# Position of the probability-times-value product in the TensorE step of the pipelined attention stage

A Trainium2 kernel in raw Bass, reviewed for correctness before it was run.

## The reference

~~~python
import math
import jax, jax.numpy as jnp
from jax import lax
import numpy as np
D_MODEL = 1024
BATCH = 1
SEQ = 256
DEPTH = 2
DEC_BATCH = 1
DEC_SEQ = 1024
PAST_LEN = 256
GRID_W = 64
N_HEADS = 16
HEAD_DIM = D_MODEL // N_HEADS
WIN_H = 8
WIN_W = 16
Q_BW = WIN_W
KEY_BW = 2 * WIN_W
CTX_QBLOCK = 128
D_FF = ((8 * D_MODEL // 3 + 255) // 256) * 256
N_BANDS = 16
PE_DIM = 1 + 2 * N_BANDS
FILT_W = 64
MOD_SHIFT = 0.05
DECAY_MIN = math.log(1e2) / 1.5
DECAY_MAX = math.log(1e2) / 0.3
N_HY = (DEPTH + 1) // 2
N_NA = DEPTH // 2
ALPHA = (2 * DEPTH) ** 0.25
BETA = (8 * DEPTH) ** -0.25
LN_EPS = 1e-5
kernel_name = "hyena_natten_deepnorm_dit_step"
def layer_norm(x, g, b):
    xf = x.astype(jnp.float32)
    mu = jnp.mean(xf, axis=-1, keepdims=True)
    var = jnp.mean(jnp.square(xf - mu), axis=-1, keepdims=True)
    return ((xf - mu) * lax.rsqrt(var + LN_EPS) * g + b).astype(x.dtype)
def ada_params(cvec, w, b):
    m = (jax.nn.silu(cvec) @ w + b)[:, None, :]
    return jnp.split(m, 6, axis=-1)
def centred_conv3(z, w, b):
    zp = jnp.pad(z, ((0, 0), (1, 1), (0, 0)))
    return zp[:, :-2] * w[0] + zp[:, 1:-1] * w[1] + zp[:, 2:] * w[2] + b
def hyena_filters(L, pe_w1, pe_b1, pe_w2, pe_b2, pe_w3, sin_freq, decay):
    t = jnp.linspace(0.0, 1.0, L, dtype=jnp.float32)[:, None]
    w = (2.0 * math.pi / L) * jnp.arange(L, dtype=jnp.float32)[:, None]
    bands = jnp.linspace(1e-4, N_BANDS - 1, N_BANDS, dtype=jnp.float32)[None, :]
    feats = jnp.concatenate([t, jnp.cos(bands * w), jnp.sin(bands * w)], axis=-1)
    hdn = jnp.sin(sin_freq[0] * (feats @ pe_w1 + pe_b1))
    hdn = jnp.sin(sin_freq[1] * (hdn @ pe_w2 + pe_b2))
    k = (hdn @ pe_w3).astype(jnp.float32) * (jnp.exp(-t * jnp.abs(decay)) + MOD_SHIFT)
    return k[:, :D_MODEL], k[:, D_MODEL:]
def bidir_long_conv(v, k_fwd, k_bwd, bias):
    L = v.shape[1]
    k_circ = jnp.concatenate([k_fwd, jnp.zeros((1, D_MODEL), jnp.float32), k_bwd[:0:-1]], axis=0)
    kf = jnp.fft.rfft(k_circ, axis=0)
    vf = jnp.fft.rfft(v.astype(jnp.float32), n=2 * L, axis=1)
    y = jnp.fft.irfft(vf * kf[None], n=2 * L, axis=1)[:, :L]
    return (y + v.astype(jnp.float32) * bias).astype(v.dtype)
def hyena_mixer(u, w_in, sconv_w, sconv_b, k_fwd, k_bwd, bias, w_out):
    z = centred_conv3(u @ w_in, sconv_w, sconv_b)
    x0, x1, v = jnp.split(z, 3, axis=-1)
    y = bidir_long_conv(v * x1, k_fwd, k_bwd, bias) * x0
    return y @ w_out
def split_heads(qkv):
    B, L, _ = qkv.shape
    qkv = qkv.reshape(B, L, 3, N_HEADS, HEAD_DIM).transpose(2, 0, 3, 1, 4)
    return qkv[0], qkv[1], qkv[2]
def merge_heads(o):
    B, H, L, d = o.shape
    return o.transpose(0, 2, 1, 3).reshape(B, L, H * d)
def na_context(h, w_qkv, w_out):
    B, S, _ = h.shape
    q, k, v = split_heads(h @ w_qkv)
    nb = S // CTX_QBLOCK
    qb = jnp.moveaxis(q.reshape(B, N_HEADS, nb, CTX_QBLOCK, HEAD_DIM), 2, 0) * HEAD_DIM ** -0.5
    def attend(qblk):
        s = jnp.einsum('bhqd,bhkd->bhqk', qblk, k).astype(jnp.float32)
        p = jax.nn.softmax(s, axis=-1).astype(v.dtype)
        return jnp.einsum('bhqk,bhkd->bhqd', p, v)
    o = jnp.moveaxis(lax.map(attend, qb), 0, 2).reshape(B, N_HEADS, S, HEAD_DIM)
    return merge_heads(o) @ w_out, k, v
def na_latent(h, k_ctx, v_ctx, w_qkv, rpb, w_out):
    B, L, _ = h.shape
    rows = L // GRID_W
    kh = min(WIN_H, rows)
    nj = GRID_W // Q_BW
    nk = kh * KEY_BW
    q, k, v = split_heads(h @ w_qkv)
    r = np.arange(rows)
    row0 = np.clip(r - kh // 2, 0, rows - kh)
    key_rows = row0[:, None] + np.arange(kh)[None, :]
    j = np.arange(nj)
    band0 = np.clip(j * Q_BW - WIN_W // 2, 0, GRID_W - KEY_BW)
    key_cols = band0[:, None] + np.arange(KEY_BW)[None, :]
    idx = (key_rows[:, None, :, None] * GRID_W + key_cols[None, :, None, :]).reshape(rows, nj, nk)
    kg = k[:, :, idx]
    vg = v[:, :, idx]
    qb = q.reshape(B, N_HEADS, rows, nj, Q_BW, HEAD_DIM) * HEAD_DIM ** -0.5
    q_cols = j[:, None] * Q_BW + np.arange(Q_BW)[None, :]
    win0 = np.clip(q_cols - WIN_W // 2, 0, GRID_W - WIN_W)
    kc = key_cols[:, None, :]
    col_ok = (kc >= win0[..., None]) & (kc < win0[..., None] + WIN_W)
    valid = np.broadcast_to(col_ok[:, :, None, :], (nj, Q_BW, kh, KEY_BW)).reshape(nj, Q_BW, nk)
    dr_i = (key_rows - r[:, None] + WIN_H - 1)[:, None, None, :, None]
    dc_i = np.clip(kc - q_cols[:, :, None] + WIN_W - 1, 0, 2 * WIN_W - 2)[None, :, :, None, :]
    bias = rpb[:, dr_i, dc_i].reshape(N_HEADS, rows, nj, Q_BW, nk).astype(jnp.float32)
    s_loc = jnp.einsum('bhrjqd,bhrjkd->bhrjqk', qb, kg).astype(jnp.float32) + bias[None]
    s_loc = jnp.where(valid, s_loc, -jnp.inf)
    s_ctx = jnp.einsum('bhrjqd,bhkd->bhrjqk', qb, k_ctx).astype(jnp.float32)
    p = jax.nn.softmax(jnp.concatenate([s_loc, s_ctx], axis=-1), axis=-1).astype(v.dtype)
    o = (jnp.einsum('bhrjqk,bhrjkd->bhrjqd', p[..., :nk], vg)
         + jnp.einsum('bhrjqk,bhkd->bhrjqd', p[..., nk:], v_ctx))
    o = o.reshape(B, N_HEADS, L, HEAD_DIM)
    return merge_heads(o) @ w_out
def swiglu(h, w_in, w_out):
    g, u = jnp.split(h @ w_in, 2, axis=-1)
    return (jax.nn.silu(g) * u) @ w_out
def setup_inputs(seed: int = 0) -> dict:
    key = jax.random.key(seed)
    ks = iter(jax.random.split(key, 40))
    f32 = jnp.float32
    def nrm(shape, scale):
        return jax.random.normal(next(ks), shape, f32) * scale
    D = D_MODEL
    return {
        "x_prompt": nrm((BATCH, SEQ, D), 1.0),
        "x_sample": nrm((DEC_BATCH, DEC_SEQ, D), 1.0),
        "cache_k": nrm((DEC_BATCH, N_NA, N_HEADS, PAST_LEN, HEAD_DIM), 1.0),
        "cache_v": nrm((DEC_BATCH, N_NA, N_HEADS, PAST_LEN, HEAD_DIM), 1.0),
        "c": nrm((DEC_BATCH, D), 1.0),
        "c_ctx": nrm((D,), 1.0),
        "ada_w": nrm((DEPTH, D, 6 * D), 0.5 * D ** -0.5),
        "ada_b": nrm((DEPTH, 6 * D), 0.02),
        "ln1_g": 1.0 + nrm((DEPTH, D), 0.02),
        "ln1_b": nrm((DEPTH, D), 0.02),
        "ln2_g": 1.0 + nrm((DEPTH, D), 0.02),
        "ln2_b": nrm((DEPTH, D), 0.02),
        "ffn_w_in": nrm((DEPTH, D, 2 * D_FF), D ** -0.5),
        "ffn_w_out": nrm((DEPTH, D_FF, D), BETA * D_FF ** -0.5),
        "hy_w_in": nrm((N_HY, D, 3 * D), D ** -0.5),
        "hy_sconv_w": nrm((N_HY, 3, 3 * D), 3 ** -0.5),
        "hy_sconv_b": nrm((N_HY, 3 * D), 0.02),
        "hy_pe_w1": nrm((N_HY, PE_DIM, FILT_W), PE_DIM ** -0.5),
        "hy_pe_b1": nrm((N_HY, FILT_W), 0.02),
        "hy_pe_w2": nrm((N_HY, FILT_W, FILT_W), FILT_W ** -0.5),
        "hy_pe_b2": nrm((N_HY, FILT_W), 0.02),
        "hy_pe_w3": nrm((N_HY, FILT_W, 2 * D), FILT_W ** -0.5),
        "hy_sin_freq": 1.0 + nrm((N_HY, 2, FILT_W), 0.1),
        "hy_decay": jax.random.uniform(next(ks), (N_HY, 2 * D), f32, DECAY_MIN, DECAY_MAX),
        "hy_bias": nrm((N_HY, D), 1.0),
        "hy_w_out": nrm((N_HY, D, D), BETA * D ** -0.5),
        "na_w_qkv": nrm((N_NA, D, 3 * D), D ** -0.5),
        "na_rpb": nrm((N_NA, N_HEADS, 2 * WIN_H - 1, 2 * WIN_W - 1), 0.1),
        "na_w_out": nrm((N_NA, D, D), BETA * D ** -0.5),
    }
def reference(x_prompt, x_sample, cache_k, cache_v, c, c_ctx, ada_w, ada_b, ln1_g, ln1_b, ln2_g, ln2_b,
              ffn_w_in, ffn_w_out, hy_w_in, hy_sconv_w, hy_sconv_b, hy_pe_w1, hy_pe_b1, hy_pe_w2, hy_pe_b2,
              hy_pe_w3, hy_sin_freq, hy_decay, hy_bias, hy_w_out, na_w_qkv, na_rpb, na_w_out):
    xp, xs = x_prompt, x_sample
    new_k, new_v = [], []
    for i in range(DEPTH):
        sh1_p, sc1_p, g1_p, sh2_p, sc2_p, g2_p = ada_params(c_ctx[None, :], ada_w[i], ada_b[i])
        sh1_s, sc1_s, g1_s, sh2_s, sc2_s, g2_s = ada_params(c, ada_w[i], ada_b[i])
        hp = xp * (1.0 + sc1_p) + sh1_p
        hs = xs * (1.0 + sc1_s) + sh1_s
        j = i // 2
        if i % 2 == 0:
            filt = (hy_pe_w1[j], hy_pe_b1[j], hy_pe_w2[j], hy_pe_b2[j], hy_pe_w3[j], hy_sin_freq[j], hy_decay[j])
            kf_p, kb_p = hyena_filters(xp.shape[1], *filt)
            kf_s, kb_s = hyena_filters(xs.shape[1], *filt)
            op = hyena_mixer(hp, hy_w_in[j], hy_sconv_w[j], hy_sconv_b[j], kf_p, kb_p, hy_bias[j], hy_w_out[j])
            os_ = hyena_mixer(hs, hy_w_in[j], hy_sconv_w[j], hy_sconv_b[j], kf_s, kb_s, hy_bias[j], hy_w_out[j])
        else:
            op, k_ctx, v_ctx = na_context(hp, na_w_qkv[j], na_w_out[j])
            new_k.append(k_ctx)
            new_v.append(v_ctx)
            os_ = na_latent(hs, cache_k[:, j], cache_v[:, j], na_w_qkv[j], na_rpb[j], na_w_out[j])
        xp = layer_norm(ALPHA * xp + g1_p * op, ln1_g[i], ln1_b[i])
        xs = layer_norm(ALPHA * xs + g1_s * os_, ln1_g[i], ln1_b[i])
        fp = swiglu(xp * (1.0 + sc2_p) + sh2_p, ffn_w_in[i], ffn_w_out[i])
        fs = swiglu(xs * (1.0 + sc2_s) + sh2_s, ffn_w_in[i], ffn_w_out[i])
        xp = layer_norm(ALPHA * xp + g2_p * fp, ln2_g[i], ln2_b[i])
        xs = layer_norm(ALPHA * xs + g2_s * fs, ln2_g[i], ln2_b[i])
    new_k_arr = jnp.stack(new_k, axis=1)
    new_v_arr = jnp.stack(new_v, axis=1)
    return (xp, xs, new_k_arr, new_v_arr)
_drawn_inputs = setup_inputs
def setup_inputs(seed=0):
    import zlib
    import numpy as np
    out = dict(_drawn_inputs(seed))
    spreads = {}
    factors = {'cache_k': 8.0, 'cache_v': 7.547, 'na_rpb': 64.0}
    for name, (base, spread) in spreads.items():
        noise = np.random.default_rng([zlib.crc32(name.encode()), seed]).standard_normal(out[name].shape)
        drawn = base * np.exp(spread * noise) if base else spread * noise
        out[name] = __import__('jax').numpy.asarray(drawn.astype(out[name].dtype))
    for name, factor in factors.items():
        out[name] = (out[name] * factor).astype(out[name].dtype)
    return out
~~~

## The kernel before

This version passed the check below.

Parts that the change does not touch are left out, as marked.

~~~python
import concourse.bass as bass
from concourse import mybir
from contextlib import ExitStack
import math
import numpy as np
F32 = mybir.dt.float32
F32R = mybir.dt.float32r
BF16 = mybir.dt.bfloat16
ALU = mybir.AluOpType
ACT = mybir.ActivationFunctionType
AX = mybir.AxisListType
D = 1024
KT = D // 128
LS, LP = 1024, 256
TOK = LS + LP
CHUNKS = ((0, 512), (512, 1024), (1024, TOK))
PARTS = ((0, LS), (LS, TOK))
DFF = 2816
FC = DFF // 256
NH, HD = 16, 64
GW = 64
ALPHA = (2 * 2) ** 0.25
EPS = 1e-5
FILT, PE_DIM = 64, 33
TWO_PI_HI = 6.28125
TWO_PI_LO = 2 * math.pi - TWO_PI_HI
MAGIC = 12582912.0
MASKED = -1e30
RPB_H, RPB_W = 23, 63
BANDS = (0, 8, 24, 32)
BIAS_X = (16, 8, 8, 0)
BIAS_T = (0, 1, 1, 2)
SH1, SC1, G1, SH2, SC2, G2 = range(6)
E_FILT, E_IN, E_FWD, E_INV, E_OUT, E_FFN, E_QKV = 20, 24, 9, 24, 8, 6 * FC, 24
def hyena_natten_step(nc, t):
    ctx = ExitStack()
    with ctx:
        names = [0]
        def sb(name, shape, dt=F32, where=ctx):
            names[0] += 1
            return where.enter_context(nc.sbuf_tensor(f"{name}_{names[0]}", shape, dt))
        def sem(name, where=ctx):
            names[0] += 1
            if where is ctx:
                return ctx.enter_context(nc.semaphore(f"{name}_{names[0]}"))
            handle = nc.alloc_semaphore(f"{name}_{names[0]}")
# ... lines 47 to 74 left out
        def dram(name, shape):
            return nc.dram_tensor(name, shape, F32).ap()
# ... lines 77 to 104 left out
        def products(pe, c, blocks, chunks, start=True, stop=True):
            for b, (blk, xh, xl, out) in enumerate(blocks):
                for term, (w, x) in enumerate(((wh, xh), (wh, xl), (wl, xh))):
                    for c0, c1 in chunks:
                        last = pe.matmul(out[:, c0:c1], w[:, c % 2, blk * 128:blk * 128 + 128], x[:, c0:c1],
                                         start=start and b == 0 and term == 0,
                                         stop=stop and b == len(blocks) - 1 and term == 2)
            return last
        def wsrc(w):
# ... lines 114 to 120 left out
        with stage() as st:
# ... lines 122 to 129 left out
            ps_mlp = st.enter_context(nc.psum_tensor("ps_mlp", [128, 1536], F32))
# ... lines 131 to 194 left out
        with stage() as st:
# ... lines 196 to 205 left out
            ps = [st.enter_context(nc.psum_tensor(f"ps_f{b}", [128, 512], F32)) for b in range(8)]
# ... lines 207 to 346 left out
        with stage() as st:
# ... lines 348 to 357 left out
            def _(dve):
                modulation(dve, coef, 0, SC1, SH1, None)
                for k in range(KT + 1):
                    if k < KT:
# ... lines 362 to 367 left out
                        ins.then_inc(xm_ok, 1)
                    if k % 2 == 0 and k:
                        dve.wait_ge(xm_ok, k)
                        dve.wait_ge(xh_ok, k)
# ... lines 372 to 392 left out
        with stage() as st:
# ... lines 394 to 396 left out
            pg = [st.enter_context(nc.psum_tensor(f"ps_in{g}", [128, 1536], F32)) for g in range(2)]
            pt = st.enter_context(nc.psum_tensor("ps_tr", [128, 512], F32))
            pa = st.enter_context(nc.psum_tensor("ps_ad", [128, 512], F32))
# ... lines 400 to 404 left out
            TR = ((0, 4, pt), (4, 8, pt), (8, 10, pa))
# ... lines 406 to 510 left out
            def _(pe):
# ... lines 512 to 528 left out
                with pe.Fori(0, 4) as i:
                    for cc in range(2):
                        for role in range(3):
# ... lines 532 to 537 left out
                            for k in range(KT):
                                if role == 2 and k == 7:
                                    pe.wait_ge(fold, i * 2 + (cc + 1))
                                    pe.wait_ge(tl_ok, 1 + i * 6 + (3 * cc - 1))
# ... lines 542 to 553 left out
        with stage() as st:
# ... lines 555 to 557 left out
            pf = [st.enter_context(nc.psum_tensor(f"ps_fw{g}", [128, 2048], F32)) for g in range(2)]
# ... lines 559 to 648 left out
        with stage() as st:
# ... lines 650 to 654 left out
            pi = [st.enter_context(nc.psum_tensor(f"ps_iv{g}", [128, 1536], F32)) for g in range(2)]
# ... lines 656 to 689 left out
            def _(pool):
                split_lo(pool, e0)
                split_lo(pool, e0 + 1)
                def step(c, i):
                    for j in range(3):
                        n = 3 * c + j + 2
                        split_lo(pool, e0 + n, i, 6, 512 if n < E_INV and n % 3 == 2 else 1024)
                rounds(step, pool)
            @block.scalar
            def _(act):
# ... lines 700 to 707 left out
                def step(c, i):
                    for j in range(3):
                        n = 3 * c + j + 2
                        split_hi(act, e0 + n, i, 6, 512 if n < E_INV and n % 3 == 2 else 1024)
                        act.wait_ge(w_used, at(e0 + 3 * c + j + 1, i, 6))
                        if j == 1:
# ... lines 714 to 769 left out
        def stage_out(layer, e0, xt, s1, s2):
            with stage() as st:
                sq = sb("sq", [128, 2, TOK], F32, st)
                pg = [st.enter_context(nc.psum_tensor(f"ps_out{layer}{g}", [128, 1536], F32)) for g in range(2)]
# ... lines 774 to 831 left out
        def stage_norm(layer, ln, xt, s1, s2, then):
            with stage() as st:
# ... lines 834 to 837 left out
                pm = st.enter_context(nc.psum_tensor(f"ps_mean{layer}{ln}", [128, 1536], F32))
                pv = st.enter_context(nc.psum_tensor(f"ps_sq{layer}{ln}", [128, 1536], F32))
# ... lines 840 to 844 left out
                if groups:
                    awr = sb("ada_raw2", [128, 2, 4, 512], F32, st)
                    row = sb("ada_row", [2, 512], F32, st)
                    pa = st.enter_context(nc.psum_tensor(f"ps_ar{ln}", [128, 512], F32))
                    pt = st.enter_context(nc.psum_tensor(f"ps_at{ln}", [128, 512], F32))
# ... lines 850 to 866 left out
                def _(pe):
# ... lines 868 to 877 left out
                    for g in range(groups):
                        if g:
                            pe.wait_ge(row_ok, g)
                        for half in range(2):
                            pe.wait_ge(a_in[half], 16 * g + 16)
                            for k in range(4):
                                last = pe.matmul(pa[0:2, :], silc[:, 4 * half + k, :], awr[:, half, k, :],
                                                 start=half == 0 and k == 0, stop=half == 1 and k == 3)
                            last.then_inc(pe_a, 1)
                        if g:
# ... lines 888 to 919 left out
                def _(dve):
# ... lines 921 to 934 left out
                    for k in range(KT + 1):
                        if k < KT:
# ... lines 937 to 940 left out
                            dve.tensor_tensor(xn[:, k % 2, :], xn[:, k % 2, :], rstd[:, :], ALU.mult).then_inc(xn_ok, 1)
                        if k >= 1 and then != "end":
                            if k >= 3:
                                dve.wait_ge(xl_ok, k - 2)
# ... lines 945 to 964 left out
        def stage_ffn(layer, e0, xt, s1, s2, last_stage):
            with stage() as st:
# ... lines 967 to 970 left out
                pg = [st.enter_context(nc.psum_tensor(f"ps_ff{layer}{g}", [128, 1536], F32)) for g in range(2)]
# ... lines 972 to 982 left out
                def _(sp):
                    def load(n, e, r):
                        for j in range(n):
                            if last_stage and r is None and e + 2 + j >= e0 + E_FFN:
                                continue
                            load_entry(sp, e + 2 + j, wsrc(at(e + 2 + j - wsh, r, 12)), r, 12)
                    rounds(lambda i, e, r: load(4, e, r), lambda i, e, r: load(2, e, r), sp)
                @block.scalar
                def _(act):
                    def step_in(i, e, r):
                        for k in range(2):
                            act.wait_ge(w_used, at(e + 2 * k + 1, r, 12))
                            if not (r is None and k == 0):
                                act.wait_ge(gated, at(2 * i + k, r, 4))
                            act.activation(sg[:, :], pg[0][:, 0:TOK], ACT.Silu).then_inc(silu, 1)
# ... lines 998 to 1001 left out
                    def step_out(i, e, r):
# ... lines 1003 to 1005 left out
                        else:
                            for m in range(8):
# ... lines 1008 to 1010 left out
                                act.activation((sg, hf)[m % 2][:, :], xt[:, m, :], ACT.Square).then_inc(sq_ok, 1)
                                if m % 4 == 3 and not last_stage:
                                    split_hi(act, e + 2 + m // 4)
                    rounds(step_in, step_out, act)
                @block.gpsimd
                def _(pool):
# ... lines 1017 to 1024 left out
                    def step_out(i, e, r):
# ... lines 1026 to 1028 left out
                        else:
                            for m in range(8):
                                pool.wait_ge(out_ok, 8 + 8 * i + m + 1)
                                pool.wait_ge(s1_ok, m + 1)
                                pool.tensor_tensor(s1[:, :], s1[:, :], xt[:, m, :], ALU.add).then_inc(s1_ok, 1)
                                if m % 4 == 3 and not last_stage:
                                    split_lo(pool, e + 2 + m // 4)
                    rounds(step_in, step_out, pool)
                @block.vector
                def _(dve):
                    dve.sem_inc(out_ok, 8)
                    dve.memset(s2[:, :], 0.0).then_inc(s2_ok, 1)
                    def step_in(i, e, r):
                        for k in range(2):
                            dve.wait_ge(w_used, at(e + 2 * k + 2, r, 12))
                            dve.wait_ge(silu, at(2 * i + k + 1, r, 4))
                            if not (r is None and k == 0):
                                dve.wait_ge(hl_ok, at(2 * i + k, r, 4))
                            dve.tensor_tensor(hf[:, :], sg[:, :], pg[1][:, 0:TOK], ALU.mult).then_inc(gated, 1)
                    def step_out(i, e, r):
                        for m in range(8):
# ... lines 1050 to 1059 left out
                            ins.then_inc(out_ok, 1)
                            if r is None and m >= 1:
                                dve.wait_ge(sq_ok, m)
                                dve.wait_ge(s2_ok, m)
# ... lines 1064 to 1071 left out
                def _(pe):
                    def step_in(i, e, r):
                        for j in range(4):
                            pe.wait_ge(w_split, at(e + j + 1, r, 12))
                            if j < 2 and r is not None:
                                pe.wait_ge((silu, gated)[j], at(2 * i, r, 4))
                                pe.wait_ge(out_ok, at(8 * (i - 1) + 7 + j, r, 16))
# ... lines 1079 to 1082 left out
                    def step_out(i, e, r):
                        pe.wait_ge(hl_ok, at(2 * i + 2, r, 4))
                        for m in range(8):
                            if m % 4 == 0:
                                pe.wait_ge(w_split, at(e + m // 4 + 1, r, 12))
                            if m < 2 and r is not None:
                                pe.wait_ge((silu, gated)[m], at(2 * i + 4, r, 4))
                            elif m < 2:
# ... lines 1091 to 1097 left out
        def stage_qkv(e0):
            with stage() as st:
# ... lines 1100 to 1106 left out
                pg = [st.enter_context(nc.psum_tensor(f"ps_qkv{g}", [128, 1536], F32)) for g in range(2)]
                pv = [st.enter_context(nc.psum_tensor(f"ps_v{g}", [128, 512], F32)) for g in range(2)]
# ... lines 1109 to 1113 left out
                EV = e0 + 16
# ... lines 1115 to 1192 left out
                def _(act):
# ... lines 1194 to 1230 left out
                    for n in range(20):
# ... lines 1232 to 1235 left out
                        if n == 0:
                            act.wait_ge(z_out[0], 1 + 32 * 4 + 48 * 4)
                            act.wait_ge(z_out[1], 1 + 32 * 4 + 48 * 4)
                        elif m >= 2 and h == 0:
                            act.wait_ge(v_out[m % 2], 16 * (m // 2))
                        act.activation(zv[m % 2][:, 4 * h:4 * h + 4, 0, :],
# ... lines 1242 to 1272 left out
                def _(pe):
# ... lines 1274 to 1283 left out
                    for n in range(20):
# ... lines 1285 to 1289 left out
                        for k in range(KT):
# ... lines 1291 to 1293 left out
                            for term, (x, w) in enumerate(((xh, vwh), (xh, vwl), (xl, vwh))):
                                last = pe.matmul(pv[h][:, :], x, w[:, k, 512 * h:512 * h + 512],
                                                 start=k == 0 and term == 0, stop=k == KT - 1 and term == 2)
                        last.then_inc(v_mm, 1)
        def layer_rest(layer, e0):
# ... lines 1299 to 1310 left out
        with stage() as st:
            U, G = 20, 10
# ... lines 1313 to 1323 left out
            ps_s = [st.enter_context(nc.psum_tensor(f"ps_s{b}", [128, 1024], F32)) for b in range(2)]
            ps_l = [st.enter_context(nc.psum_tensor(f"ps_l{b}", [128, 512], F32)) for b in range(2)]
            ps_c = st.enter_context(nc.psum_tensor("ps_c", [128, 512], F32))
            ps_o = st.enter_context(nc.psum_tensor("ps_o", [128, 512], F32))
# ... lines 1328 to 1344 left out
            def local_at(i, c):
                return i * 16 + c
            def group_at(i, c):
                return i * G + c
            def backwards(ap):
                (ps, pn), (sa, na), (sb_, nb) = ap.ap
                return bass.AP(ap.tensor, ap.offset + (na - 1) * sa + (nb - 1) * sb_, [[ps, pn], [-sa, na], [-sb_, nb]])
            def grid(ap, r0, rows, c0, cols):
                return ap.rearrange("p (r c) -> p r c", c=GW)[:, r0:r0 + rows, c0:c0 + cols]
            def p_loc(x, u):
                s = 6 * (u // 2 % 2) + 3 * (u % 2)
                return x[:, s:s + 5:2, :]
            def p_ctx(x, g):
                s = 14 + 4 * (g % 2)
                return x[:, s:s + 4, :]
            def width(u):
                return 640 if local(u) else 256
            def views(a, i, g):
                hh, j, _ = unit(2 * g)
                rows = slice(64 * hh, 64 * hh + 64)
                if j is None:
                    return a[rows, i, LS:TOK], ps_o[rows, 0:256]
                return grid(a[rows, i, 0:LS], 0, 16, 16 * j, 16), ps_o[rows, 0:256].rearrange("p (r c) -> p r c", c=16)
            def run(eng, prologue, step):
                prologue()
                step(0, 0, False)
                with eng.Fori(0, 7) as i:
                    for g in range(1, G + 1):
                        step(i, g, False)
                for g in range(1, G + 1):
                    step(7, g, True)
            def scored(g, last):
                return not (last and g >= G - 1)
            @block.sync
            def _(sp):
                def load_qk(pair, hh):
                    rows = slice(64 * hh, 64 * hh + 64)
                    for hl in range(2):
                        for half in range(2):
                            sp.dma_start(qq[64 * half:64 * half + 64, hh, hl, :].bitcast(F32),
                                         q_d[hl, pair, rows, :]).then_inc(kq_in[hh], 16)
                    for hl in range(2):
                        sp.dma_start(kk[64 * hl:64 * hl + 64, hh, :].bitcast(F32),
                                     k_d[hl, pair, rows, :]).then_inc(kq_in[hh], 16)
                def load_bias(pair, hh):
                    for r in range(8):
                        table = t["rpb"][pair * 2 + hh, :]
                        src = bass.AP(table.tensor, table.offset + ((r + 1) * RPB_W - 15), [[1, 16], [1, 16 * RPB_W]])
                        sp.dma_start(bias[16 * r:16 * r + 16, hh, :, :].rearrange("p a b -> p (a b)"),
                                     src).then_inc(b_in[hh], 16)
                def load_v(pair, n):
                    if n < 4:
                        v = v_d[0:LS, pair, :, :].rearrange("(b r c) s d -> r c b (s d)", r=4, c=GW)
                        for r in range(4):
                            sp.dma_start(vt[32 * r:32 * r + 32, 4 * n:4 * n + 4, :, :].rearrange("p b s d -> p b (s d)").bitcast(F32),
                                         v[r, BANDS[n]:BANDS[n] + 32, :, :]).then_inc(v_in[n], 16)
                    elif n == 4:
                        sp.dma_start(vt[:, 16:18, :, :].bitcast(F32), vc_d[pair, :, :, :, :]).then_inc(v_in[n], 16)
                    else:
                        sp.dma_start(vt[:, 18:20, :, :].rearrange("p b s d -> p b (s d)").bitcast(F32),
                                     v_d[LS:TOK, pair, :, :].rearrange("(b k) s d -> k b (s d)", k=128)).then_inc(v_in[n], 16)
                load_qk(0, 0)
                flat = t["mask"].rearrange("p a b -> p (a b)")
                for n in range(2):
                    if n:
                        sp.wait_ge(mk_ok, 1)
                    sp.dma_start(pb[:, :, :].rearrange("p a b -> p (a b)")[:, 0:1152],
                                 flat[:, 1152 * n:1152 * n + 1152]).then_inc(m_in, 16)
                    if n == 0:
                        load_bias(0, 0)
                for n in (0, 4, 1, 2, 3, 5):
                    load_v(0, n)
                load_qk(0, 1)
                load_bias(0, 1)
                with sp.Fori(1, 8) as i:
                    sp.wait_ge(s_mm, unit_at(i, 10 - U))
                    load_qk(i, 0)
                    sp.wait_ge(bm_ok, local_at(i, 8 - 16))
                    load_bias(i, 0)
                    for n in range(3):
                        sp.wait_ge(pv_mm, group_at(i, PV0 + 6 + n - G))
                        load_v(i, n)
                    sp.wait_ge(s_mm, unit_at(i, 20 - U))
                    load_qk(i, 1)
                    sp.wait_ge(bm_ok, local_at(i, 16 - 16))
                    sp.wait_ge(pv_mm, group_at(i, PV0 + 9 - G))
                    load_v(i, 4)
                    load_v(i, 3)
                    load_bias(i, 1)
                    sp.wait_ge(pv_mm, group_at(i, PV0 + 10 - G))
                    load_v(i, 5)
            @block.tensor
            def _(pe):
                def scores(i, u):
                    hh, j, half = unit(u)
                    if u % 10 == 0:
                        pe.wait_ge(kq_in[hh], i * 96 + (96 * (u // U) + 96))
                    if u >= 2:
                        pe.wait_ge(sm_ok, unit_at(i, u - 1))
                    out = ps_s[u % 2]
                    c0 = LS + 128 * half if j is None else 256 * j + 128 * half
                    if j is None:
                        parts = ((out[:, 0:256], kk[:, hh, LS:TOK]),)
                    else:
                        k = kk[:, hh, 0:LS]
                        parts = ((out[:, 0:256], kk[:, hh, TOK:1536]),
                                 (out[:, 256:512].rearrange("p (r c) -> p r c", c=32), grid(k, 4 * half, 8, BANDS[j], 32)),
                                 (out[:, 512:640].rearrange("p (r c) -> p r c", c=32), grid(k, 4 * half + 8, 4, BANDS[j], 32)))
                    for dst, keys in parts:
                        for hl in range(2):
                            last = pe.matmul(dst, qq[:, hh, hl, c0:c0 + 128], keys, start=hl == 0, stop=hl == 1)
                    last.then_inc(s_mm, 1)
                def turn(dst, u, b):
                    return pe.transpose(dst, pb[:, u % U % 3, 128 * b:128 * b + 128], ident[:, :])
                def turn_local(i, u):
                    pe.wait_ge(pn_ok, unit_at(i, u + 1))
                    if u >= 2:
                        pe.wait_ge(ll_ok, local_at(i, locals_before(u - 1)))
                    for b in range(3):
                        last = turn(ps_l[u % 2][:, 128 * b:128 * b + 128], u, 2 + b)
                    last.then_inc(tl_mm, 1)
                def turn_ctx(i, g):
                    if g:
                        pe.wait_ge(lc_ok, group_at(i, g))
                    for half in range(2):
                        pe.wait_ge(pn_ok, unit_at(i, 2 * g + half + 1))
                        for b in range(2):
                            last = turn(ps_c[:, 256 * b + 128 * half:256 * b + 128 * half + 128], 2 * g + half, b)
                        last.then_inc(tc_mm, 1)
                def mix(i, g):
                    hh, j, _ = unit(2 * g)
                    if g == 0:
                        pe.wait_ge(v_in[4], i * 16 + 16)
                    if hh == 0:
                        if j is None:
                            pe.wait_ge(v_in[5], i * 16 + 16)
                        else:
                            pe.wait_ge(v_in[j], i * 64 + 64)
                    if j is not None:
                        pe.wait_ge(ll_ok, local_at(i, locals_before(2 * g + 2)))
                    pe.wait_ge(lc_ok, group_at(i, g + 1))
                    pe.wait_ge(ol_ok, group_at(i, OL0 + g))
                    s, c = 6 * (g % 2), 14 + 4 * (g % 2)
                    v0 = 16 if j is not None else 18
                    uses = [(v0, c, 0, 256)]
                    if j is not None:
                        uses += [(4 * j, s, 0, 128), (4 * j + 3, s + 7, 128, 128), (4 * j + 1, s + 2, 0, 256),
                                 (4 * j + 2, s + 4, 0, 256)]
                    uses += [(v0 + 1, c + 2, 0, 256)]
                    for n, (b, x0, q0, nq) in enumerate(uses):
                        for term, (hl, x) in enumerate(((0, pth), (0, ptl), (1, pth))):
                            last = pe.matmul(ps_o[:, q0:q0 + nq], vt[:, b, hl, :],
                                             x[:, x0:x0 + nq // 128, :].rearrange("p a b -> p (a b)"),
                                             start=n == 0 and term == 0, stop=n == len(uses) - 1 and term == 2)
                    last.then_inc(pv_mm, 1)
                def prologue():
                    pe.sem_inc(pv_mm, PV0)
                    scores(0, 0)
                    scores(0, 1)
                def step(i, g, last):
                    for half in range(2):
                        if scored(g, last):
                            scores(i, 2 * g + 2 + half)
                        if local(2 * g) and not (last and g == G):
                            turn_local(i, 2 * g + half)
                    if not (last and g == G):
                        turn_ctx(i, g)
                    if g:
                        mix(i, g - 1)
                run(pe, prologue, step)
            @block.scalar
            def _(act):
                def exps(i, u):
                    p, q = pb[:, u % U % 3, 0:width(u)], stat[:, u % 4, :]
                    act.wait_ge(sm_ok, unit_at(i, u + 1))
                    act.activation(p, p, ACT.Exp, scale=-1.0, bias=q[:, 0:1], accum_out=q[:, 1:2]).then_inc(p_exp, 1)
                def high_local(i, u):
                    act.wait_ge(tl_mm, local_at(i, locals_before(u) + 1))
                    if u >= 2:
                        act.wait_ge(pv_mm, group_at(i, PV0 + u // 2 - 1))
                    act.activation(p_loc(pth, u), ps_l[u % 2][:, 0:384].rearrange("p (b n) -> p b n", n=128),
                                   ACT.Copy).then_inc(hl_ok, 1)
                def high_ctx(i, g):
                    act.wait_ge(tc_mm, unit_at(i, 2 * g + 2))
                    if g:
                        act.wait_ge(pv_mm, group_at(i, PV0 + g - 1))
                    act.activation(p_ctx(pth, g), ps_c[:, :].rearrange("p (b n) -> p b n", n=128),
                                   ACT.Copy).then_inc(hc_ok, 1)
                def out_high(i, g):
                    act.wait_ge(pv_mm, group_at(i, PV0 + g + 1))
                    dst, src = views(a_h, i, g)
                    act.activation(dst, src, ACT.Copy).then_inc(oh_ok, 1)
                def prologue():
                    for n in range(2):
                        act.wait_ge(m_in, 16 * n + 16)
                        act.activation(mask[:, :, :].rearrange("p a b -> p (a b)")[:, 1152 * n:1152 * n + 1152],
                                       pb[:, :, :].rearrange("p a b -> p (a b)")[:, 0:1152], ACT.Copy).then_inc(mk_ok, 1)
                    exps(0, 0)
                    exps(0, 1)
                def step(i, g, last):
                    turned = not (last and g == G)
                    if turned and local(2 * g):
                        high_local(i, 2 * g)
                    if scored(g, last):
                        exps(i, 2 * g + 2)
                    if turned and local(2 * g):
                        high_local(i, 2 * g + 1)
                    if turned:
                        high_ctx(i, g)
                    if scored(g, last):
                        exps(i, 2 * g + 3)
                    if g:
                        out_high(i, g - 1)
                run(act, prologue, step)
            @block.gpsimd
            def _(pool):
                def bias_mask(i, u):
                    if not local(u):
                        return
                    hh, j, half = unit(u)
                    if u >= 2:
                        pool.wait_ge(sm_ok, unit_at(i, u - 1))
                    if u % 10 == 0:
                        pool.wait_ge(b_in[hh], i * 128 + (128 * (u // U) + 128))
                    x = BIAS_X[j]
                    pool.tensor_tensor(bm[:, u % 2, 256:640].rearrange("p (r c) -> p r c", c=32),
                                       mask[:, 3 * half + BIAS_T[j], :].rearrange("p (r c) -> p r c", c=32),
                                       backwards(bias[:, hh, 4 * half:4 * half + 12, 31 - x:63 - x]),
                                       ALU.subtract).then_inc(bm_ok, 1)
                def norm(i, u):
                    p = pb[:, u % U % 3, 0:width(u)]
                    pool.wait_ge(rr_ok, unit_at(i, u + 1))
                    pool.sem_inc(turn, 1)
                    pool.tensor_scalar(p, p, stat[:, u % 4, 2:3], 1.0, ALU.mult, ALU.mult).then_inc(pn_ok, 1)
                def prologue():
                    pool.memset(bm[:, :, 0:256], 0.0)
                    pool.wait_ge(mk_ok, 2)
                    for u in range(3):
                        bias_mask(0, u)
                    norm(0, 0)
                    bias_mask(0, 3)
                    norm(0, 1)
                def step(i, g, last):
                    for half in range(2):
                        if not (last and g >= G - 2):
                            bias_mask(i, 2 * g + 4 + half)
                        if scored(g, last):
                            norm(i, 2 * g + 2 + half)
                run(pool, prologue, step)
            @block.vector
            def _(dve):
                def minima(i, u):
                    w = width(u)
                    dve.wait_ge(s_mm, unit_at(i, u + 1))
                    if local(u):
                        dve.wait_ge(bm_ok, local_at(i, locals_before(u) + 1))
                    else:
                        dve.wait_ge(bm_ok, local_at(i, locals_before(u)))
                    before = u - (2 if u % U < 2 else 5 if u % U == 2 else 3)
                    if before >= 0:
                        dve.wait_ge(tc_mm, unit_at(i, before + 1))
                    dve.sem_inc(turn_v, 1)
                    dve.tensor_tensor_reduce(out=pb[:, u % U % 3, 0:w], in0=ps_s[u % 2][:, 0:w], in1=bm[:, u % 2, 0:w],
                                             scale=1.0, scalar=3.0e38, op0=ALU.add, op1=ALU.min,
                                             accum_out=stat[:, u % 4, 0:1]).then_inc(sm_ok, 1)
                def recip(i, u):
                    q = stat[:, u % 4, :]
                    dve.wait_ge(p_exp, unit_at(i, u + 1))
                    dve.reciprocal(q[:, 2:3], q[:, 1:2]).then_inc(rr_ok, 1)
                def low_local(i, u):
                    dve.wait_ge(hl_ok, local_at(i, locals_before(u) + 1))
                    dve.tensor_tensor(p_loc(ptl, u), ps_l[u % 2][:, 0:384].rearrange("p (b n) -> p b n", n=128),
                                      p_loc(pth, u).bitcast(F32), ALU.subtract).then_inc(ll_ok, 1)
                def low_ctx(i, g):
                    dve.wait_ge(hc_ok, group_at(i, g + 1))
                    dve.tensor_tensor(p_ctx(ptl, g), ps_c[:, :].rearrange("p (b n) -> p b n", n=128),
                                      p_ctx(pth, g).bitcast(F32), ALU.subtract).then_inc(lc_ok, 1)
                def out_low(i, g):
                    dve.wait_ge(oh_ok, group_at(i, g + 1))
                    dst, src = views(a_l, i, g)
                    hi = views(a_h, i, g)[0]
                    dve.tensor_tensor(dst, src, hi.bitcast(F32), ALU.subtract).then_inc(ol_ok, 1)
                def prologue():
                    dve.sem_inc(ol_ok, OL0)
                    minima(0, 0)
                    minima(0, 1)
                    recip(0, 0)
                    recip(0, 1)
                def step(i, g, last):
                    turned = not (last and g == G)
                    if scored(g, last):
                        minima(i, 2 * g + 2)
                    if g >= 2:
                        out_low(i, g - 2)
                    if turned and local(2 * g):
                        low_local(i, 2 * g)
                    if scored(g, last):
                        minima(i, 2 * g + 3)
                        recip(i, 2 * g + 2)
                    if turned and local(2 * g):
                        low_local(i, 2 * g + 1)
                    if turned:
                        low_ctx(i, g)
                    if scored(g, last):
                        recip(i, 2 * g + 3)
                    if g == G:
                        out_low(i, G - 1)
                run(dve, prologue, step)
        e0 = layer_rest(1, e0)
        assert e0 - wsh == t["w_all"].shape[0], (e0 - wsh, t["w_all"].shape)
def host_layout(inputs):
    f = np.float32
    g = {k: np.asarray(v) for k, v in inputs.items()}
    out = {}
    def cols(v):
        return v.reshape(-1, 128).T
    def entry(w):
        return w.reshape(-1, 128, 128).transpose(1, 0, 2).reshape(128, -1)
    def basis(b):
        e = np.zeros((128, 1024), f)
        x = entry(b.astype(f))
        e[:, :x.shape[1]] = x
        return e
    out["x"] = np.concatenate([g["x_sample"][0], g["x_prompt"][0]], 0).T.reshape(KT, 128, TOK)
    out["cvec"] = np.stack([g["c"][0], g["c_ctx"]], -1).reshape(8, 128, 2).transpose(1, 0, 2)
    conv = np.concatenate([g["hy_sconv_w"][0], g["hy_sconv_b"]], 0).reshape(4, 3, 8, 128)[:, [1, 2, 0]]
    conv = conv.transpose(3, 2, 1, 0).reshape(128, 96)
    ln = np.stack([g[n][l] for l in range(2) for n in ("ln1_g", "ln1_b", "ln2_g", "ln2_b")]).reshape(8, 8, 128)
    out["par"] = np.concatenate([conv, ln.transpose(2, 0, 1).reshape(128, 64), cols(g["hy_bias"][0]),
                                 cols(g["ada_b"].reshape(-1))], 1)
    out["ident"] = np.eye(128, dtype=f)
    out["ada"] = g["ada_w"][0].reshape(8, 128, 48, 128).transpose(2, 1, 0, 3).reshape(48, 128, 1024)
    out["ada_g"] = g["ada_w"].transpose(1, 0, 2).reshape(8, 128, 24, 512)[:, :, 10:].transpose(2, 1, 0, 3).reshape(14, 128, 4096)
    out["pe_w1"], out["pe_w2"] = g["hy_pe_w1"][0], g["hy_pe_w2"][0]
# ... lines 1679 to 1743 left out
    mask = np.zeros((2, 3, 8, 16, 12, 32), f)
    for half in range(2):
        for j in (0, 1, 3):
            for r in range(8):
                row0 = min(max(8 * half + r - 4, 0), 8) - 4 * half
                for c in range(16):
                    col0 = min(max(16 * j + c - 8, 0), 48) - BANDS[j]
                    m = np.full((12, 32), -MASKED, f)
                    m[row0:row0 + 8, col0:col0 + 16] = 0
                    mask[half, BIAS_T[j], r, c] = m
    out["mask"] = mask.reshape(2, 3, 128, 384).transpose(2, 0, 1, 3).reshape(128, 6, 384)
    return {k: np.ascontiguousarray(v, dtype=f) for k, v in out.items()}
def kernel(**inputs):
# ... lines 1757 to 1760 left out
    t = {k: nc.dram_tensor("in_" + k, v.shape, F32, kind="ExternalInput").ap() for k, v in arrays.items()}
    outs = {"y": (KT, 128, TOK), "nk": (8, 128, LP), "nv": (LP, D)}
    for k, s in outs.items():
        t[k] = nc.dram_tensor("out_" + k, s, F32, kind="ExternalOutput").ap()
# ... lines 1765 to 1772 left out
~~~

## The change

The attention stage is software-pipelined over units and groups of two units. On TensorE, each step scores the next two units, transposes the current group's probabilities and multiplies the previous group's probabilities by the values. The change issues that product between the two halves of the step, once the first half's scores and local transposes are out. TensorE then has dense work while the other engines finish the second half, and `out_high` and `out_low` can start earlier.

~~~diff
--- before.py
+++ after.py
@@ -1506,12 +1506,12 @@
                         if scored(g, last):
                             scores(i, 2 * g + 2 + half)
                         if local(2 * g) and not (last and g == G):
                             turn_local(i, 2 * g + half)
+                        if g and half == 0:
+                            mix(i, g - 1)
                     if not (last and g == G):
                         turn_ctx(i, g)
-                    if g:
-                        mix(i, g - 1)
                 run(pe, prologue, step)
             @block.scalar
             def _(act):
                 def exps(i, u):
~~~

## The check

The check is the build for the chip, then a run in the instruction-level simulator with its race detector on. The run must end, and the outputs must be finite and agree with the reference within bounds. The ways it can end:

A. it passes
B. a data race: two accesses to the same memory (SBUF, PSUM or DRAM) that nothing orders, a PSUM bank conflict among them
C. a semaphore race: a wait that different increments can meet, or an increment or clear that is not ordered with a wait and can change what the wait sees
D. deadlock or hang: instructions wait on each other for ever, whether the build finds the cycle, the simulator stops, or the run times out
E. NaN or inf turns up in an output or on the way
F. wrong values: finite, but they differ from the reference by more than the check allows
G. a read of memory that was never written or still holds another tile's data, or an access out of bounds
H. the build refuses the kernel: no space, an operand or instruction that the hardware rules do not allow, or a check of the builder such as low-precision accumulation
I. the chip stops the program with an error

## The review, before the run

**New TensorE order.** Step g now issues `scores(2g+2)`, `turn_local(2g)`, `mix(g-1)`, `scores(2g+3)`, `turn_local(2g+1)`, `turn_ctx(g)`. Previously `mix(g-1)` came last, after `turn_ctx(g)`. No semaphore is added or removed and the totals per trip are unchanged. The risk is therefore whether anything `mix(g-1)` waits for depends on instructions that now follow it. Each engine runs its own stream in program order (the Trainium skill, "Trainium Architecture — The Big Picture").

**What `mix(g-1)` waits for.**
- `ll_ok` up to `locals_before(2g)`: the last is `low_local(2g-1)`, in VectorE step g-1. Safe.
- `lc_ok` at g: `low_ctx(g-1)`, in VectorE step g-1. Safe.
- `v_in[...]`: loads on the sync queue, gated by earlier `pv_mm`, `s_mm` and `bm_ok` counts. Safe.
- `pe.wait_ge(ol_ok, group_at(i, OL0 + g))` with g-1 substituted. `dve.sem_inc(ol_ok, OL0)` cancels the offset, so this needs `out_low(g-2)`. That sits in VectorE step g, after `minima(i, 2 * g + 2)`.

The last wait deserves the least trust, because it ties `mix(g-1)` to a `minima` of the same step.

**What `minima(2g+2)` waits for.**
- `s_mm` for `scores(2g+2)`, which TensorE issues before the moved `mix`. Safe.
- `bm_ok` from `bias_mask`, in GpSimd step g-1 or earlier. Safe.
- `tc_mm` at `before + 1`, because the `pb` slot `u % U % 3` must have been transposed out.

For ordinary u, `before = u - 3 = 2g-1`. The wait is `tc_mm >= 2g`, met by `turn_ctx(g-1)` in the previous step. Steps 1 to 8 therefore progress.

**The wrap at g = 9.** Here u = 20 and `u % U` is 0, so `before = u - 2 = 18`. Units 18 and 20 both use slot 0. The wait becomes `tc_mm >= unit_at(i, 19)`. `turn_ctx` adds one per half, so groups 0 to 8 leave `tc_mm` at 18 in pair 0. Count 19 comes only from the first half of `turn_ctx(0, 9)`.

Pair 0, step 9:
- TensorE issues `scores(0, 20)`. Units 18 and 19 are the context group, so there is no `turn_local`. It then enters `mix(0, 8)` and waits for `ol_ok >= OL0 + 8`.
- `ol_ok` stands at `OL0 + 7`, since `out_low(0, 6)` ran in VectorE step 8. The next increment is `out_low(0, 7)`.
- VectorE is at `minima(0, 20)`, ahead of `out_low(0, 7)`, waiting for `tc_mm >= 19`.
- `turn_ctx(0, 9)` is behind `mix(0, 8)` on TensorE.

TensorE waits for VectorE and VectorE waits for TensorE. No other engine increments `ol_ok` or `tc_mm`. `scored(9, last)` is false only in the final pair, so the cycle is met in the first `Fori` trip. In the old order `turn_ctx(9)` preceded `mix(8)`: it released `minima(20)`, then `out_low(7)`, then `mix(8)`.

**Other state, checked for an earlier failure.**
- `ps_o`: `mix` overwrites it only after `ol_ok`. `out_high` waits on `pv_mm` and `out_low` on `oh_ok`. Ordered.
- `pth`/`ptl`: `mix(g-1)` reads the other parity from the one group g writes. `high_local` and `high_ctx` of group g+1 wait for `pv_mm` at `PV0 + g`, and the VectorE low parts follow `hl_ok`/`hc_ok`. Ordered.
- `ps_s`, `ps_l`, `ps_c`: their `sm_ok`, `ll_ok` and `lc_ok` guards are unchanged. `mix` touches none of them.
- `vt` reloads wait on `pv_mm` counts, which still mean a finished `mix`. Safe.
- Accumulation flags: the `ps_o` group stays contiguous within `mix`, with one `start` and one `stop`.
- Shapes, dtypes, allocation and numerics are untouched.

Nothing found fails before step 9 of pair 0.

Chances: A 2%, B 1%, C 1%, D 94%, E 0.5%, F 0.5%, G 0.5%, H 0.5%, I 0%.

Forecast: D.

## The result

The version deadlocked.

~~~text
DeadlockException: Deadlock detected!
simulate(): machine quiescent with 43 timeline(s) still parked — deadlock:
  core 0 I-10305: parked on DeviceAcquire { device: Engine { engine: Activation, component: WAIT_STAGE }, role: OTHER, parts: DeviceParts { mask: 65535, mode: 0 } }
  core 0 I-10305: parked on SemWait { wait: SyncWait { sync_type: semaphore, id: 121, ant_name: Some("sm_ok_239"), wait_mode: sem_ge_reg, wait_value: None, wait_reg: Some("Activation_tmp_10302") }, receive_overhead_ns: 8 }
  core 0 I-10307: parked on DeviceAcquire { device: Engine { engine: Activation, component: WAIT_STAGE }, role: OTHER, parts: DeviceParts { mask: 65535, mode: 0 } }
  core 0 I-10626: parked on SemWait { wait: SyncWait { sync_type: semaphore, id: 121, ant_name: Some("sm_ok_239"), wait_mode: sem_ge_reg, wait_value: None, wait_reg: Some("Pool_tmp_10623") }, receive_overhead_ns: 35 }
  core 0 I-10628: parked on DeviceAcquire { device: Engine { engine: Pool, component: WAIT_STAGE }, role: OTHER, parts: DeviceParts { mask: 65535, mode: 0 } }
  core 0 I-11084: parked on SemWait { wait: SyncWait { sync_type: semaphore, id: 126, ant_name: Some("tc_mm_244"), wait_mode: sem_ge_reg, wait_value: None, wait_reg: Some("DVE_tmp_11041") }, receive_overhead_ns: 11 }
  core 0 I-14540: parked on SemWait { wait: SyncWait { sync_type: semaphore, id: 131, ant_name: Some("pv_mm_249"), wait_mode: sem_ge_reg, wait_value: None, wait_reg: Some("SP_tmp_8813") }, receive_overhead_ns: 0 }
  core 0 I-9528: parked on DeviceAcquire { device: Engine { engine: PE, component: WAIT_STAGE }, role: OTHER, parts: DeviceParts { mask: 65535, mode: 0 } }
  core 0 I-9528: parked on SemWait { wait: SyncWait { sync_type: semaphore, id: 133, ant_name: Some("ol_ok_251"), wait_mode: sem_ge_reg, wait_value: None, wait_reg: Some("PE_tmp_9524") }, receive_overhead_ns: 29 }
  core 0 I-9529: parked on DeviceAcquire { device: Engine { engine: PE, component: WAIT_STAGE }, role: OTHER, parts: DeviceParts { mask: 65535, mode: 0 } }
  core 0 I-9530: parked on DeviceAcquire { device: Engine { engine: PE, component: WAIT_STAGE }, role: OTHER, parts: DeviceParts { mask: 65535, mode: 0 } }
  core 0 I-9531: parked on DeviceAcquire { device: Engine { engine: PE, component: WAIT_STAGE }, role: OTHER, parts: DeviceParts { mask: 65535, mode: 0 } }
  core 0 I-9532: parked on DeviceAcquire { device: Engine { engine: PE, component: WAIT_STAGE }, role: OTHER, parts: DeviceParts { mask: 65535, mode: 0 } }
[cut]
~~~

## The repair

A later version passed the same check. Against the failing version:

~~~diff
--- before.py
+++ after.py
@@ -1626,22 +1626,22 @@
                     dve.tensor_tensor(dst, src, hi.bitcast(F32), ALU.subtract).then_inc(ol_ok, 1)
                 def prologue():
                     dve.sem_inc(ol_ok, OL0)
                     minima(0, 0)
                     minima(0, 1)
                     recip(0, 0)
                     recip(0, 1)
                 def step(i, g, last):
                     turned = not (last and g == G)
+                    if g >= 2:
+                        out_low(i, g - 2)
                     if scored(g, last):
                         minima(i, 2 * g + 2)
-                    if g >= 2:
-                        out_low(i, g - 2)
                     if turned and local(2 * g):
                         low_local(i, 2 * g)
                     if scored(g, last):
                         minima(i, 2 * g + 3)
                         recip(i, 2 * g + 2)
                     if turned and local(2 * g):
                         low_local(i, 2 * g + 1)
                     if turned:
                         low_ctx(i, g)
~~~

## Why

**The fault.** The change moved `mix(i, g - 1)` on TensorE ahead of `turn_ctx(i, g)`. VectorE still ran `minima(i, 2 * g + 2)` ahead of `out_low(i, g - 2)`. At step 9 of a pair, in every pair but the last, these two orders close a cycle.

**The arithmetic.** `unit_at` is in lines left out. It is read here as `i * U + c`, by analogy with `local_at` and `group_at`. The step in question is g = 9 of the first `Fori` trip, i = 0.

- `minima(0, 20)`: `u % U` is 0, so `before = 18` and the wait is `tc_mm >= 19`. Units 18 and 20 share `pb` slot 0.
- `turn_ctx` adds one per half, so groups 0 to 8 leave `tc_mm` at 18. Count 19 comes from the first half of `turn_ctx(0, 9)`.
- `mix(0, 8)` waits for `ol_ok >= OL0 + 8`. `out_low(0, 0)` to `out_low(0, 6)`, run in VectorE steps 2 to 8, leave it at `OL0 + 7`. The next increment is `out_low(0, 7)`.

**Code order.** On TensorE, `mix(0, 8)` stands before `turn_ctx(0, 9)`. On VectorE, `minima(0, 20)` stands before `out_low(0, 7)`. So TensorE at `mix(0, 8)` waits for an increment behind VectorE's `minima(0, 20)`. VectorE there waits for an increment behind TensorE's `mix(0, 8)`.

**The message fits.** A PE instruction is parked on `ol_ok_251` and a DVE one on `tc_mm_244`. The others follow:

- Activation is parked on `sm_ok_239`; `exps(0, 20)` needs the 21st minimum.
- Pool is parked on the same semaphore; `bias_mask(0, 22)` also needs 21.
- The sync queue is parked on `pv_mm_249`. This fits its trip i = 1, where the wait before `load_v(i, 4)` asks for `PV0 + 9`. Eight finished products give `PV0 + 8`.

**Why only there.** Other even units ask for less: `before` is `u - 3`, or `u - 5` where `u % U` is 2. Those counts are met before TensorE reaches the moved `mix`. The odd unit `2g + 3` usually asks for `tc_mm >= 2g + 1`, which `turn_ctx(g)` of the same step supplies. From g = 2 on, that `minima` stands after `out_low(g - 2)` on VectorE, so `mix(g - 1)` is already free.

**The repair.** It leaves TensorE as changed and moves the two lines `if g >= 2:` and `out_low(i, g - 2)` above `minima(i, 2 * g + 2)`. Nothing else changes.

At step 9, `out_low(0, 7)` waits for `oh_ok`, which `out_high(0, 7)` raises at the end of Activation's step 8. That rests only on work of step 8 and earlier. Then `mix(0, 8)` goes, `scores(0, 21)` and `turn_ctx(0, 9)` follow, and `minima(0, 20)` is released. This removes an edge of the cycle; no wait is weakened or dropped, so it is a cure. Putting `mix` back after `turn_ctx` also works, since the earlier version passed.

**Not settled.** The message prints registers instead of wait values, so trip and step come from the count above. The thread list is cut. No timings are shown, so whether either order is faster is unknown.

## On a chip

It would very likely hang on a chip too, since the cycle lies in the engines' instruction order and semaphore waits; this was not run on a chip. The Trainium skill page "Debugging Trainium Hangs" names unsatisfiable semaphore waits as a cause of kernel hangs, and its TensorE page lets only weight loads move ahead, so `turn_ctx` would not overtake `mix`.

## The review in hindsight

The forecast was right, and so was the cycle. The deciding step was not to stop at the ordinary case but to evaluate `before` where `u % U` wraps: "Here u = 20 and `u % U` is 0, so `before = u - 2 = 18`." That turned the wait from one met by the previous step into one met by the same step's `turn_ctx`. The parked semaphores on PE and DVE match it.

One flaw is real. The review concludes "Steps 1 to 8 therefore progress" after checking `minima(2g+2)` alone. `minima(2g+3)` has `before = 2g` in the ordinary case, so it asks for `tc_mm >= 2g + 1`. The first half of `turn_ctx(g)` supplies that, in the same step and now behind `mix(g-1)`. The conclusion still holds, because from g = 2 on `out_low(g - 2)` precedes `minima(i, 2 * g + 3)` on VectorE, and at g = 1 the `ol_ok` count that `mix` needs comes from before the step. That line should have been quoted. It also points to the repair: the same kind of wait is harmless once `out_low` stands ahead of it.

## What to carry to other kernels

When an instruction moves earlier in one engine's stream, list what now stands behind it, and check whether anything it waits for depends on those instructions through another engine's order. Unchanged totals of increments and waits do not rule out a cycle. Evaluate every wait at the wrap of a modular slot index, where the distance back to the slot's last user can shrink. If a cycle appears, reordering the other engine so that the releasing work comes before the blocking wait can break it without weakening any guard.
